# A change to a kernel

A Trainium2 kernel in raw Bass. Each change is traced through the code before it is run; then its result is given, and at the end why.

## The inputs

From the reference program:

~~~python
D_MODEL = 1024
BATCH = 1
SEQ = 256
DEPTH = 2
GRID_W = 64
CTX_LEN = 256
N_MIXERS = 2
N_ATTN_LAYERS = (DEPTH + N_MIXERS - 1) // N_MIXERS
N_RET_LAYERS = DEPTH // N_MIXERS
HEAD_DIM = 64
N_HEADS = D_MODEL // HEAD_DIM
N_KV_HEADS = N_HEADS // 4
GQA_GROUP = N_HEADS // N_KV_HEADS
WINDOW = 128
ATTN_BLOCK = 128
ATTN_PROJ = (N_HEADS + 2 * N_KV_HEADS) * HEAD_DIM
RET_HEADS = D_MODEL // 256
RET_QK_DIM = D_MODEL // RET_HEADS
RET_V_DIM = 2 * D_MODEL // RET_HEADS
RET_VWIDTH = 2 * D_MODEL
RET_CHUNK = 128
RET_PROJ = 2 * D_MODEL + 2 * RET_VWIDTH
D_FF = -(-8 * D_MODEL // (3 * 256)) * 256
ROPE_BASE = 10000.0
EPS = 1e-6
NEG_INF = -1e30
CHUNK = 64
WIN_CHUNKS = WINDOW // CHUNK
BAND = (WIN_CHUNKS + 1) * CHUNK
ATTN_WIDTH = D_MODEL // 2
N_Q_HEADS = ATTN_WIDTH // HEAD_DIM
N_KV_HEADS_2 = N_Q_HEADS // 4
KV_WIDTH = N_KV_HEADS_2 * HEAD_DIM
LRU_WIDTH = D_MODEL
LRU_BLOCKS = 16
LRU_BLOCK = LRU_WIDTH // LRU_BLOCKS
CONV_WIDTH = 4
LRU_C = 8.0
N_MEM = 256
def setup_inputs(seed=0):
    out = dict(first_inputs(seed))
    for name, value in second_inputs(seed + 1).items():
        if name != "x":
            out[name + "_2"] = value
    return out
def setup_inputs(seed=0):
    import zlib
    import numpy as np
    out = dict(_drawn_inputs(seed))
    spreads = {}
    factors = {'norm1_g': 6.348,
     'norm2_g': 5.336,
     'attn_q_norm': 8.0,
     'attn_k_norm': 8.0,
     'attn_sink': 8.0,
     'ret_gn_g': 8.0,
     'gate_bias_2': 3.754,
     'attn_sinks_2': 200.0,
     'lru_ba_2': 64.0,
     'lru_bx_2': 200.0,
     'mem_norm_2': 8.0,
     'ffn1_norm_2': 8.0,
     'w_attn_out_2': 12.498,
     'conv_w_2': 7.709,
     'conv_b_2': 64.0,
     'lru_wa_2': 8.0,
     'lru_wx_2': 24.435,
     'lru_lambda_2': 8.0,
     'ffn2_norm_2': 8.0,
     'w_lru_out_2': 2.852}
    for name, (base, spread) in spreads.items():
        noise = np.random.default_rng([zlib.crc32(name.encode()), seed]).standard_normal(out[name].shape)
        drawn = base * np.exp(spread * noise) if base else spread * noise
        out[name] = jnp.asarray(drawn.astype(out[name].dtype))
    for name, factor in factors.items():
        out[name] = (out[name] * factor).astype(out[name].dtype)
    return out
~~~

## The kernel

This version passes the check below. Parts that the changes do not touch are left out, as marked.

~~~python
from contextlib import ExitStack
import numpy as np
import concourse.bass as bass
from concourse import mybir
F32 = mybir.dt.float32
F32R = mybir.dt.float32r
ALU = mybir.AluOpType
ACT = mybir.ActivationFunctionType
P = 128
D = 1024
DC = D // P
S = 256
FF = 2816
FC = FF // P
COLS = 256
KCH = 4
SLOTS = 4
# ... lines 18 to 21 left out
RH, RQ, RV = 4, 256, 512
# ... lines 23 to 32 left out
        half = axis // 2
# ... lines 34 to 65 left out
class Job:
    def __init__(self, unit_chunks, ends, iters, acts_from=0):
# ... lines 68 to 70 left out
        self.body = len(unit_chunks)
        self.per = len(ends)
        self.unit0 = self.block0 = self.unit_step = self.block_step = 0
        assert self.body % SLOTS == 0 and self.per % 2 == 0
    def unit(self, l, it, p):
        return self.unit0 + p + it * self.body + (l * self.unit_step if self.unit_step else 0)
# ... lines 77 to 82 left out
    def loaded(self, l, it, p):
        return 16 * (self.unit0 // SLOTS + p // SLOTS + 1) + it * (16 * self.body // SLOTS) \
            + (l * (16 * self.unit_step // SLOTS) if self.unit_step else 0)
def columns(k_chunks, n):
    per_block = [KCH] * (k_chunks // KCH) + ([k_chunks % KCH] if k_chunks % KCH else [])
    blocks = 2
    while len(per_block) * blocks % SLOTS:
# ... lines 90 to 93 left out
SECOND = ["gua", "dna", "memk", "memv", "xr", "yr", "q", "kvlru", "gates", "cq", "lru_out", "attn_out",
          "mem_out", "w_out", "gub", "dnb"]
def plan():
    two = lambda n: columns(DC, n)
    jobs = {
# ... lines 99 to 103 left out
        "attn_out": columns(4, D), "lru_out": two(D), "mem_out": columns(4, D), "w_out": two(D),
# ... lines 105 to 107 left out
    for name in FIRST + SECOND:
# ... lines 109 to 111 left out
        u += jobs[name].iters * jobs[name].body
# ... lines 113 to 121 left out
def side_unit(k):
    first = JOBS[SIDE[0]]
    name = SIDE[0] if k < first.body * first.iters else SIDE[1]
    k -= 0 if name == SIDE[0] else first.body * first.iters
    return name, k // JOBS[name].body, k % JOBS[name].body
SIDE_UNITS = sum(JOBS[n].body * JOBS[n].iters for n in SIDE)
# ... lines 128 to 133 left out
        name, it, p = side_unit(k)
# ... lines 135 to 155 left out
def build(nc, a, out, const_at):
    J = JOBS
    st = ExitStack()
    with st:
# ... lines 160 to 163 left out
        raw = sb("raw", [P, SLOTS, KCH, COLS])
        w_hi = sb("w_hi", [P, SLOTS, KCH, COLS], F32R)
        w_lo = sb("w_lo", [P, SLOTS, KCH, COLS], F32R)
        xT = sb("xT", [P, DC, 2 * S])
        h_hi = sb("h_hi", [P, DC, 2 * S], F32R)
        h_lo = sb("h_lo", [P, DC, 2 * S], F32R)
# ... lines 170 to 236 left out
        z_hi = h_hi[:].rearrange("p c (u t) -> p (c u) t", u=2)
        z_lo = h_lo[:].rearrange("p c (u t) -> p (c u) t", u=2)
        acc = st.enter_context(nc.psum_tensor("acc", [P, 2, 2, 512], F32))
        wk = st.enter_context(nc.psum_tensor("wk", [P, 4, 512], F32))
# ... lines 241 to 245 left out
        load = [sem(f"load{k}") for k in range(SLOTS)]
# ... lines 247 to 271 left out
        swp_ok, rot_ok, rope_ok = sem("swp_ok"), sem("rot_ok"), sem("rope_ok")
        dx_in, dx_e, dc_e, d_ok, rs_ok, rp_ok, ro_ok = [sem(k) for k in ("dx_in", "dx_e", "dc_e", "d_ok", "rs_ok", "rp_ok", "ro_ok")]
        dx_a, bn_ok, mv_ok, gs_ok, gr_ok, y_ok, yt_ok, z_ok, zh_ok, z_done = [sem(k) for k in (
            "dx_a", "bn_ok", "mv_ok", "gs_ok", "gr_ok", "y_ok", "yt_ok", "z_ok", "zh_ok", "z_done")]
        cur_ok, conv_ok, xch_ok, xc_ok, zero_ok = [sem(k) for k in ("cur_ok", "conv_ok", "xch_ok", "xc_ok", "zero_ok")]
        e2_ok, cl_ok, mu_ok, gx_ok, b_ok, scan_ok, lru_ok, lruh_ok, lru_done = [sem(k) for k in (
            "e2_ok", "cl_ok", "mu_ok", "gx_ok", "b_ok", "scan_ok", "lru_ok", "lruh_ok", "lru_done")]
        vt_ok, v2_ok, bias_ok = sem("vt_ok"), sem("v2_ok"), sem("bias_ok")
        sum2_ok, mg_ok, mgh_ok, mg_done = [sem(k) for k in ("sum2_ok", "mg_ok", "mgh_ok", "mg_done")]
        soft_ok, pad_ok, z_part = [sem(k) for k in ("soft_ok", "pad_ok", "z_part")]
        fin_t, fin_ok, stored = sem("fin_t"), sem("fin_ok"), sem("stored")
        def const(name):
            o, n = const_at[name]
            return a["shape_constants"][:, o:o + n]
        def chunks(w, k0, nk):
            return w[k0 * P:(k0 + nk) * P, :].rearrange("(k p) n -> p k n", p=P)
        def groups_first():
            gs = []
            for h in range(HEADS):
                for ctx in range(2):
                    half = slice(64 * (h % 2), 64 * (h % 2) + 64)
                    keys = slice(S, 2 * S) if ctx else slice(0, 2 * S)
                    tiles = range(2, 4) if ctx else range(4)
                    gs.append(dict(
                        q=[qk[half, h // 2, ctx * S + r * P:ctx * S + (r + 1) * P] for r in range(2)],
                        k=k_dup[half, h // GROUP, keys], nk=keys.stop - keys.start,
                        mask=[window[:, r, keys] for r in range(2)], sink=sinks[:, h:h + 1], scale=HD ** -0.5,
                        v=[v_tok[:, t, 64 * (h // GROUP):64 * (h // GROUP) + 64] for t in tiles],
                        out=o_ps[h // 2 % 2][half, ctx * S:(ctx + 1) * S], pair=h // 2, last=(h % 2 and ctx),
                        probs=probs, probs_t=probs_t, acc=o_ps[h // 2 % 2][:, 0:2 * S],
                        hi=h_hi[:, h // 2, :], lo=h_lo[:, h // 2, :]))
            return gs
        def groups_window():
            gs = []
            for h in range(WH):
                half = slice(64 * (h % 2), 64 * (h % 2) + 64)
                gs.append(dict(
                    q=[q_2[half, h // 2, r * P:(r + 1) * P] for r in range(2)], k=k_d[half, h // 4, :], nk=S,
                    mask=[bias2[:, h % 2, r * S:(r + 1) * S] for r in range(2)], bias=True, sink=sink_l[:, h:h + 1],
                    scale=HD ** -0.5, v=[v_2[:, t, 64 * (h // 4):64 * (h // 4) + 64] for t in range(2)],
                    out=o_ps[h // 2 % 2][half, 0:S], pair=h // 2, last=h % 2, probs=probs2, probs_t=probs_t2,
                    acc=o_ps[h // 2 % 2][:, 0:S], hi=h_hi[:, h // 2, 0:S], lo=h_lo[:, h // 2, 0:S]))
            return gs
        def groups_memory():
            gs = []
            for h in range(MH):
                gs.append(dict(
                    q=[cq_2[:, h, r * P:(r + 1) * P] for r in range(2)], k=km[:, h, :], nk=S, mask=[nomask[:, :]] * 2,
                    sink=None, scale=P ** -0.5, v=[vm[:, t, P * h:P * h + P] for t in range(2)],
                    out=o_ps[h % 2][:, 0:S], pair=PAIRS_WIN + h, last=True, probs=probs2, probs_t=probs_t2, acc=o_ps[h % 2][:, 0:S],
                    hi=h_hi[:, 4 + h, 0:S], lo=h_lo[:, 4 + h, 0:S]))
            return gs
        def normed_in(n, half):
            return nf if not half else nf_c if isinstance(n, int) else nf_m
        def norm_sums(n, half):
            return wk[:, 2 if half else 3, 0:S]
        def attn_base(which, l):
            if which == "first":
                return 0, 0
            return ITEMS0 + l * (ITEMS_WIN + ITEMS_MEM), PAIRS0 + l * (PAIRS_WIN + PAIRS_MEM)
        T_LAG, N_LAG, O_LAG, H_LAG, L_LAG = 3, 2, 5, 7, 8
        def attn_steps(groups):
            return range(2 * len(groups) - 2 + L_LAG + 1)
# ... lines 335 to 344 stand in the diff
            def stream(name, src, l=None):
                job = J[name]
                def one(it):
                    for p in range(job.body):
                        sp.wait_ge(lo_done, job.unit(l, it, p) + 1)
                        s = src(l, it, p)
                        slot = raw[:, p % SLOTS]
                        dst = slot[:, 0:s.shape[1], :] if s.shape[2] == COLS else \
                            slot[:, 0:2, :].rearrange("p k n -> p (k n)").rearrange("p (c j) -> p c j", j=64)
                        sp.dma_start(dst, s).then_inc(load[p % SLOTS], 16)
                if job.iters == 1:
                    one(0)
                else:
                    with sp.Fori(0, job.iters) as it:
                        one(it)
            def plain(w, k_chunks, col0=0, n=None):
                per = -(-k_chunks // KCH)
                n = n or w.shape[-1]
                def src(l, it, p):
                    m = w if l is None else w[l]
                    b, u = divmod(p, per)
                    blocks = 2
                    while per * blocks % SLOTS:
                        blocks += 2
                    k0 = u * KCH
                    view = chunks(m, k0, min(KCH, k_chunks - k0))[:, :, col0:col0 + n]
                    wide = view[:, :, bass.ts(it, blocks * COLS)]
                    return wide[:, :, b * COLS:(b + 1) * COLS]
                return src
            def gate_up(gate, up):
                def src(l, it, p):
                    b, u = divmod(p, 2)
                    m = (gate, up)[b] if l is None else (gate, up)[b][l]
                    return chunks(m, u * KCH, KCH)[:, :, bass.ts(it, COLS)]
                return src
            sp.dma_start(ident[:, :], const("ident")).then_inc(in_prm0, 16)
            sp.dma_start(prm_rows[0:96, 0, :], a["ada_b"].rearrange("l (r f) -> (l r) f", f=P)).then_inc(in_prm0, 16)
            sp.dma_start(prm_rows[96:104, 0, :], a["c"].rearrange("l (r f) -> (l r) f", f=P)).then_inc(in_prm0, 16)
            sp.dma_start(prm_rows[104:112, 0, :], a["c_ctx"].rearrange("(r f) -> r f", f=P)).then_inc(in_prm0, 16)
            sp.dma_start(prm_rows[112:128, 0, :], a["norm1_g"].rearrange("l (r f) -> (l r) f", f=P)).then_inc(in_prm0, 16)
            stream("ada0a", plain(a["ada_w"][0], DC, 0, 2 * D))
            wqkv = a["attn_w_qkv"][0]
            stream("q0", plain(wqkv, DC, 0, D))
            stream("kv0", plain(wqkv, DC, D, 512))
            stream("ada0b", plain(a["ada_w"][0], DC, 2 * D, 4 * D))
            stream("ada1", plain(a["ada_w"][1], DC))
            stream("wo0", plain(a["attn_w_o"][0], DC))
            stream("gu0", gate_up(a["ffn_w_in"][0][:, 0:FF], a["ffn_w_in"][0][:, FF:2 * FF]))
            stream("dn0", plain(a["ffn_w_out"][0], FC))
            wr = a["ret_w_qkvg"][0]
            stream("rq", plain(wr, DC, 0, D))
            stream("rk", plain(wr, DC, D, D))
            stream("rv", plain(wr, DC, 2 * D, 2 * D))
            stream("rg", plain(wr, DC, 4 * D, 2 * D))
            stream("rwo", plain(a["ret_w_o"][0], 16))
            stream("gu1", gate_up(a["ffn_w_in"][1][:, 0:FF], a["ffn_w_in"][1][:, FF:2 * FF]))
            stream("dn1", plain(a["ffn_w_out"][1], FC))
            with sp.Fori(0, LAYERS2) as l:
                stream("gua", gate_up(a["ffn1_w_gate_2"], a["ffn1_w_up_2"]), l)
                stream("dna", plain(a["ffn1_w_down_2"], FC), l)
                stream("memk", plain(a["w_mem_kv_2"], DC, 0, 512), l)
                stream("memv", plain(a["w_mem_kv_2"], DC, 512, 512), l)
                w_in = a["w_in_2"]
                stream("xr", plain(w_in, DC, 768, D), l)
                stream("yr", plain(w_in, DC, 768 + D, D), l)
                def q_unit(l, it, p):
                    rows_l = w_in.rearrange("l k n -> (l k) n")[bass.ds(l * D + p % 2 * KCH * P, KCH * P), :]
                    return chunks(rows_l, 0, KCH)[:, :, p // 2 * COLS:(p // 2 + 1) * COLS]
                stream("q", q_unit, l)
                def kvlru(l, it, p):
                    if p < 2:
                        return chunks(w_in[l], p * KCH, KCH)[:, :, 512:768]
# ... lines 417 to 420 left out
                stream("lru_out", plain(a["w_lru_out_2"], DC), l)
# ... lines 422 to 431 left out
        def _(pool):
# ... lines 433 to 464 left out
            for n, name in enumerate(("ahead", "behind", "since")):
# ... lines 466 to 471 left out
            with pool.Fori(0, LAYERS2) as l:
                pool.wait_ge(xch_ok, 1 + l)
                pool.tensor_tensor(h_lo[:, :, S:2 * S], XC[:], h_hi[:, :, S:2 * S], ALU.subtract).then_inc(xc_ok, 1)
# ... lines 475 to 477 left out
                for h in range(WH):
                    if h == 2:
# ... lines 480 to 482 left out
                        pool.tensor_tensor(h_lo[:, :, S:2 * S], XC[:], h_hi[:, :, S:2 * S], ALU.subtract).then_inc(lru_done, 1)
# ... lines 484 to 489 left out
        def _(pe):
            def unit_ready(job, l, it, p):
                pe.wait_ge(lo_done, job.unit(l, it, p) + SLOTS + 1)
            def slot_free(job, l, it, b):
                pe.wait_ge(acc_free, job.block(l, it, b) + 1)
            def product(name, l=None, hi=h_hi, lo=h_lo, tok=slice(0, S), rows_of=None, needs=None, normed=None, squared=False):
                job = J[name]
                per = job.body // job.per
                def one(it):
                    for p in range(job.body):
                        b, u = divmod(p, per)
                        if u == 0:
                            slot_free(job, l, it, b)
# ... lines 503 to 505 left out
                        nk, s, last = job.unit_chunks[p], p % SLOTS, u == per - 1
                        tokens_major = rows_of if not callable(rows_of) else rows_of(b)
                        if tokens_major:
                            for n, r in enumerate(tokens_major):
                                packed = len(tokens_major) > 2
                                o = acc[:, b % 2, n // 2, (n % 2) * S:(n % 2) * S + S] if packed else acc[:, b % 2, n, 0:S]
                                for k in range(nk):
                                    x = slice(r * P, (r + 1) * P)
                                    kk = u * KCH + k
                                    for i, (xs, ws) in enumerate(((hi, w_hi), (hi, w_lo), (lo, w_hi))):
                                        mm = pe.matmul(o, xs[:, kk, x], ws[:, s, k, :],
                                                       start=(u == 0 and k == 0 and i == 0 and not (packed and n % 2)),
                                                       stop=(last and k == nk - 1 and i == 2), skip_group_check=packed)
                        else:
                            t = tok if not callable(tok) else tok(b)
                            for cb in range(2):
                                o = acc[:, b % 2, cb, 0:t.stop - t.start]
                                for k in range(nk):
                                    kk = u * KCH + k
                                    if normed is not None and cb == 0 and b == 0:
                                        pe.wait_ge(h_ok, normed + kk + 1)
                                    c = slice(cb * P, (cb + 1) * P)
                                    for i, (ws, xs) in enumerate(((w_hi, hi), (w_hi, lo), (w_lo, hi))):
                                        mm = pe.matmul(o, ws[:, s, k, c], xs[:, kk, t],
                                                       start=(u == 0 and k == 0 and i == 0),
                                                       stop=(last and k == nk - 1 and i == 2))
                        mm.then_inc(units_used, 1)
# ... lines 533 to 543 left out
            def modulation_unit(name, it, p):
                job = J[name]
                b, u = divmod(p, 2)
                if u == 0:
                    slot_free(job, None, it, b)
                unit_ready(job, None, it, p)
                for k in range(KCH):
                    for i, ws in enumerate((w_hi, w_lo)):
                        mm = pe.matmul(acc[0:4, b % 2, 0, 0:S], c_parts[:, u * KCH + k, :], ws[:, p % SLOTS, k, :],
                                       start=(u == 0 and k == 0 and i == 0), stop=(u == 1 and k == KCH - 1 and i == 1))
                mm.then_inc(units_used, 1)
# ... lines 555 to 559 left out
            def sum_squares(name, l, n):
                blocks = J[name].iters * J[name].per
                pe.wait_ge(sqb_ok, squared_before(name, l) + n + 1)
                for c in range(2):
                    mm = pe.matmul(wk[:, 3, 0:S], ones[:, :], sq_of[:, n % 2, c, :], start=(n == 0 and c == 0),
                                   stop=(n == blocks - 1 and c == 1))
                if n == blocks - 1:
                    mm.then_inc(ss_ok, 1)
            def norm(n, half, l=None):
                pe.wait_ge(sq_ok, n + 1 if l is None else 7 + l)
                src, dst = normed_in(n, half), norm_sums(n, half)
                for c in range(DC):
                    mm = pe.matmul(dst, ones[:, :], src[:, c, :], start=(c == 0), stop=(c == DC - 1))
                mm.then_inc(ss_ok, 1)
            def turn_in(src, s, banks):
                pe.wait_ge(s, 32)
                for g in range(4):
# ... lines 577 to 581 left out
                    for c in range(2):
                        for r in range(2):
                            f = r * D + (2 * g + c) * P
                            mm = pe.transpose(dst[:, c, r * P:(r + 1) * P], src[:, f:f + P], ident[:, :])
                    mm.then_inc(turned, 1)
            def attention(which, groups, l=None, beside=None, turns={}):
# ... lines 588 to 590 left out
                for i in attn_steps(groups):
                    if i < len(items):
                        g, r = items[i]
                        G = groups[g]
# ... lines 595 to 598 left out
                    if 0 <= j < len(items):
                        g, r = items[j]
                        G = groups[g]
# ... lines 602 to 604 left out
                        for t in range(G["nk"] // P):
                            mm = pe.transpose(pt_ps[j % 2][:, t * P:(t + 1) * P], G["probs"][:, j % 4, t * P:(t + 1) * P], ident[:, :])
                        for n, (name, c) in enumerate(turns.get(j, [])):
                            mm = turn_chunk(name, c, pt_ps[j % 2][:, S + 2 * n:S + 2 * n + 2])
                        mm.then_inc(t_ok, 1)
                    g = group_at(i, O_LAG, groups)
                    if g is not None:
                        G = groups[g]
# ... lines 613 to 616 left out
                        for t in range(tiles):
                            mm = pe.matmul(G["out"], G["v"][t], G["probs_t"][:, g % 2, t, :], start=(t == 0),
                                           stop=(t == tiles - 1), skip_group_check=True)
                        mm.then_inc(o_ok, 1)
# ... lines 621 to 627 left out
            def turn_parameters(dst, tiles):
                for t in tiles:
                    n = (P, CUR, CUR, PRM3)[t]
                    mm = pe.transpose(dst[:, t * P:t * P + n], prm_rows[0:n, t, :], ident[0:n, 0:n])
                mm.then_inc(prm_t, 1)
            turn_parameters(wk[:, 3], range(1))
            pe.wait_ge(c_lo_ok, 1)
            for it in range(2):
                for p in range(J["ada0a"].body):
# ... lines 637 to 639 left out
            with pe.Fori(2, J["ada0a"].iters) as it:
                for p in range(J["ada0a"].body):
# ... lines 642 to 645 left out
            for c in range(16):
                mm = turn_chunk("ada0a", c, wk[:, 0, 2 * c:2 * c + 2])
            mm.then_inc(ada_sum, 1)
# ... lines 649 to 651 left out
            both = slice(0, 2 * S)
# ... lines 653 to 687 left out
            def scores(h):
                pe.wait_ge(rope_ok, 8)
                for kt in range(4):
                    if h and kt % 2 == 0:
                        pe.wait_ge(rp_ok, 2 * (h - 1) + kt // 2 + 1)
                    for d in range(2):
                        mm = pe.matmul(wk[:, kt // 2, (kt % 2) * S:(kt % 2) * S + S], r_k[:, 2 * h + d, kt * P:(kt + 1) * P],
                                       r_q[:, 2 * h + d, :], start=(d == 0), stop=(d == 1))
                    if kt % 2:
                        mm.then_inc(rs_ok, 1)
            def values(h):
# ... lines 699 to 702 left out
                for r in range(2):
                    if h >= 2:
                        pe.wait_ge(y_ok, 2 * (h - 2) + r + 1)
                    for kt in range(4):
                        mm = pe.matmul(ro_ps[h % 2][r], r_p[:, kt, r * P:(r + 1) * P], r_v[:, kt, RV * h:RV * (h + 1)],
                                       start=(kt == 0), stop=(kt == 3))
                    mm.then_inc(ro_ok, 1)
            def turn_y(h):
                if h:
                    pe.wait_ge(z_ok, h)
                else:
                    pe.wait_ge(acc_free, J["rg"].done())
                for r in range(2):
                    pe.wait_ge(y_ok, 2 * h + r + 1)
                    for c in range(4):
                        o = ry_ps[h][c // 2][:, (c % 2) * S + r * P:(c % 2) * S + (r + 1) * P]
                        mm = pe.transpose(o, r_y[:, r, c * P:(c + 1) * P], ident[:, :])
                mm.then_inc(yt_ok, 1)
            for h in range(RH):
                scores(h)
                values(h)
                if h:
                    turn_y(h - 1)
            turn_y(RH - 1)
            pe.wait_ge(z_ok, RH - 1)
            product("rwo", hi=z_hi, lo=z_lo, needs=lambda u, b: (z_done, u + 1), squared=True)
            turn_in(rows, in_m, [wk[:, 0], wk[:, 1], wk[:, 2], wk[:, 0]])
            product("gu1", normed=8 * 6)
            product("dn1", hi=hid_hi, lo=hid_lo, needs=lambda u, b: (hid_ok, 11 + min(2 * u + 2, 11)), squared=True)
            mem = slice(S, 2 * S)
            with pe.Fori(0, LAYERS2) as l:
                n0 = NORMS1 + l * 4
                product("gua", l, normed=8 * NORMS1 + l * 32)
                norm(n0 + 1, 1, l)
                product("dna", l, hi=hid_hi, lo=hid_lo, needs=lambda u, b: (hid_ok, 22 + min(2 * u + 2, 11) + l * 22), squared=True)
                product("memk", l, tok=mem, needs=lambda u, b: (h_ok, 8 * (NORMS1 + 2) + l * 32))
                product("memv", l, rows_of=range(2, 4))
                product("xr", l, normed=8 * (NORMS1 + 2) + l * 32)
                product("yr", l)
                product("q", l)
                job = J["kvlru"]
                slot_free(job, l, 0, 0)
                slot_free(job, l, 0, 1)
                for p in range(2):
                    unit_ready(job, l, 0, p)
                    for cb in range(2):
                        for k in range(KCH):
                            for i, (ws, xs) in enumerate(((w_hi, h_hi), (w_hi, h_lo), (w_lo, h_hi))):
                                mm = pe.matmul(acc[:, cb, 0, 0:S], ws[:, p, k, cb * P:(cb + 1) * P], xs[:, p * KCH + k, 0:S],
                                               start=(p == 0 and k == 0 and i == 0), stop=(p == 1 and k == KCH - 1 and i == 2))
                    mm.then_inc(units_used, 1)
                pe.wait_ge(xc_ok, 1 + l)
                for p in range(2, 4):
                    unit_ready(job, l, 0, p)
                    wh, wl = w_diag[:, p - 2, 0], w_diag[:, p - 2, 1]
                    for c in range(DC):
                        b = 2 * (p - 1) + c // 4
                        if c % 4 == 0:
                            slot_free(job, l, 0, b)
                        o = acc[:, b % 2, (c % 4) // 2, (c % 2) * S:(c % 2) * S + S]
                        for i, (w, x) in enumerate(((wh, h_hi), (wh, h_lo), (wl, h_hi))):
                            mm = pe.matmul(o, w[:, c * P:(c + 1) * P], x[:, c, mem], start=(i == 0), stop=(i == 2))
                    mm.then_inc(units_used, 1)
                product("gates", l)
                pe.wait_ge(acc_free, J["kvlru"].done(l))
                for r in range(2):
                    mm = pe.transpose(wk[:, 3, r * P:(r + 1) * P], v_T[:, r * P:(r + 1) * P], ident[:, :])
                mm.then_inc(vt_ok, 1)
                product("cq", l)
                pe.wait_ge(acc_free, J["cq"].done(l))
# ... lines 773 to 794 stand in the diff
                product("mem_out", l, hi=h_hi[:, 4:8, :], lo=h_lo[:, 4:8, :])
                product("w_out", l, tok=mem, needs=lambda u, b: (mg_done, 2 * u + 2 + l * 4), squared=True)
                product("gub", l, normed=8 * (NORMS1 + 3) + l * 32)
                product("dnb", l, hi=hid_hi, lo=hid_lo, needs=lambda u, b: (hid_ok, 33 + min(2 * u + 2, 11) + l * 22), squared=True)
            pe.wait_ge(nf_ok, 8 * (NORM_LAST + 1))
            for r in range(2):
                for c in range(DC):
                    g = 2 * r + c // 4
                    mm = pe.transpose(wk[:, g, (c % 4) * P:(c % 4 + 1) * P] if g < 3 else acc[:, 0, 0, (c % 4) * P:(c % 4 + 1) * P],
                                      nf[:, c, r * P:(r + 1) * P], ident[:, :])
                    if c % 4 == 3:
                        mm.then_inc(fin_t, 1)
        @block.scalar
        def _(act):
            def split(job, l, it, p):
                s, nk = p % SLOTS, job.unit_chunks[p]
                act.wait_ge(load[s], job.loaded(l, it, p))
                act.wait_ge(units_used, job.unit(l, it, p) + 1)
                act.copy(w_hi[:, s, 0:nk, :], raw[:, s, 0:nk, :]).then_inc(hi_done, 1)
            def split_diag(job, l, p):
                act.wait_ge(load[p], job.loaded(l, 0, p))
                act.wait_ge(zero_ok, 1 + l)
                src = raw[:, p, 0:2, :].rearrange("p k n -> p (k n)").rearrange("p (c j) -> p c j", j=64)
                dst = w_diag[:, p - 2, 0].rearrange("p (c j) -> p c j", j=P)
                act.copy(dst[0:64, :, 0:64], src[0:64])
                act.copy(dst[64:128, :, 64:128], src[64:128]).then_inc(hi_done, 1)
            def block_done(job, l, it, b):
                act.wait_ge(units_used, job.unit(l, it, job.ends[b]) + SLOTS + 1)
            def ending(job, e):
                return [b for b in range(job.per) if job.ends[b] == e]
            def step(name, evac, l, it, p):
                job = J[name]
                if name == "kvlru" and p >= 2:
                    split_diag(job, l, p)
                else:
                    split(job, l, it, p)
            def evacuate(name, evac, l, it, e):
                for b in ending(J[name], e):
                    if evac:
                        block_done(J[name], l, it, b)
                        evac(l, it, b)
            def head(name, l=None, prev=None, prev_evac=None):
                for p in range(LAG):
                    step(name, None, l, 0, p)
                    if prev:
                        evacuate(prev, prev_evac, l, J[prev].iters - 1, J[prev].body + p - LAG)
            def rest(name, evac, l=None, table=None, between=()):
                job = J[name]
                if table:
                    act.preload_act_table(table)
                for p in range(LAG, job.body):
                    step(name, evac, l, 0, p)
                    evacuate(name, evac, l, 0, p - LAG)
                def one(it):
                    for p in range(job.body):
                        step(name, evac, l, it, p)
                        if p < LAG:
                            evacuate(name, evac, l, it - 1, job.body + p - LAG)
                        else:
                            evacuate(name, evac, l, it, p - LAG)
                for n, other in enumerate(between):
                    if n:
                        one(n)
                    other()
# ... lines 859 to 862 left out
            def tail(prev, evac, l=None):
                for p in range(LAG):
                    evacuate(prev, evac, l, J[prev].iters - 1, J[prev].body + p - LAG)
            def squares(n, half, x_from):
                t = slice(half * S, half * S + S)
# ... lines 868 to 878 left out
            def deviations(n, half, shift=None, split_out=True, layer=0, between=None):
                t = slice(half * S, half * S + S)
# ... lines 881 to 885 left out
                if split_out:
                    for c in range(DC):
                        act.wait_ge(nf_ok, n * 8 + c + 1)
                        if shift is not None:
                            act.activation(h_hi[:, c, t], src[:, c, :], ACT.Identity, bias=mod[:, layer, shift * 8 + c, half:half + 1])\
                                .then_inc(nh_ok, 1)
                        else:
                            act.copy(h_hi[:, c, t], src[:, c, :]).then_inc(nh_ok, 1)
                        if between:
                            between(c)
            def attention(which, groups, l=None, beside=None, turns={}):
# ... lines 897 to 900 left out
                for i in attn_steps(groups):
                    if beside:
                        beside(i)
                    if i < len(items):
                        g, r = items[i]
                        G = groups[g]
# ... lines 907 to 915 left out
                    if 0 <= j < len(items):
                        g, r = items[j]
                        G = groups[g]
# ... lines 919 to 922 left out
                        for n, (name, c) in enumerate(turns.get(j, [])):
# ... lines 924 to 998 left out
            def gates_e(l, it, b):
                for cb in range(2):
                    col = cur[:, bass.ts(it, 4)][:, 2 * b + cb:2 * b + cb + 1]
                    ins = act.activation(gates[:, bass.ts(it, 4), :][:, 2 * b + cb, :], acc[:, b, cb, 0:S], ACT.Sigmoid, bias=col)
# ... lines 1003 to 1022 left out
            def mem_out(l, it, b):
                act.wait_ge(mg_ok, 1 + b + l * 4)
                act.copy(h_hi[:, 2 * b:2 * b + 2, S:2 * S], gates[:, 2 * b:2 * b + 2, :]).then_inc(mgh_ok, 1)
# ... lines 1026 to 1117 left out
            with act.Fori(0, LAYERS2) as l:
# ... lines 1119 to 1137 left out
                act.copy(h_hi[:, :, S:2 * S], XC[:]).then_inc(xch_ok, 1)
# ... lines 1139 to 1154 left out
                act.copy(h_hi[:, :, S:2 * S], XC[:]).then_inc(lruh_ok, 1)
                rest("cq", cq_e, l)
                head("lru_out", l, "cq", cq_e)
                def recurrence_out(i):
                    for k in range(OUT_UNITS + LAG):
                        it, p = divmod(k, J["lru_out"].body)
                        if k >= LAG and split_step(k) == i:
                            if k < OUT_UNITS:
                                step("lru_out", None, l, it, p)
                            else:
                                step("attn_out", None, l, 0, k - OUT_UNITS)
                attention("second", groups_window() + groups_memory(), l, recurrence_out)
# ... lines 1167 to 1182 left out
        def _(dve):
            def split(job, l, it, p):
                s, nk = p % SLOTS, job.unit_chunks[p]
                dve.wait_ge(hi_done, job.unit(l, it, p) + 1)
                dve.tensor_tensor(w_lo[:, s, 0:nk, :], raw[:, s, 0:nk, :], w_hi[:, s, 0:nk, :], ALU.subtract).then_inc(lo_done, 1)
# ... lines 1188 to 1193 left out
            def block_done(job, l, it, b):
                dve.wait_ge(units_used, job.unit(l, it, job.ends[b]) + SLOTS + 1)
# ... lines 1196 to 1208 left out
            def head(name, l=None, prev=None, prev_evac=None):
                for p in range(LAG):
                    step(name, l, 0, p)
                    if prev:
                        evacuate(prev, prev_evac, l, J[prev].iters - 1, J[prev].body + p - LAG)
            def rest(name, evac, l=None, between=()):
                job = J[name]
                for p in range(LAG, job.body):
                    step(name, l, 0, p)
                    evacuate(name, evac, l, 0, p - LAG)
                def one(it):
                    for p in range(job.body):
                        step(name, l, it, p)
                        if p < LAG:
                            evacuate(name, evac, l, it - 1, job.body + p - LAG)
                        else:
                            evacuate(name, evac, l, it, p - LAG)
                for n, other in enumerate(between):
# ... lines 1227 to 1233 left out
            def tail(prev, evac, l=None):
                for p in range(LAG):
                    evacuate(prev, evac, l, J[prev].iters - 1, J[prev].body + p - LAG)
            def norm(n, half, gain_of, shift=None, split_out=True, layer=0, between=None):
                t = slice(half * S, half * S + S)
# ... lines 1239 to 1244 left out
                def low(c):
                    dve.wait_ge(nh_ok, n * 8 + c + 1)
                    if shift is not None:
                        dve.scalar_tensor_tensor(h_lo[:, c, t], nf_n[:, c, :], mod[:, layer, shift * 8 + c, half:half + 1], h_hi[:, c, t],
                                                 ALU.add, ALU.subtract).then_inc(h_ok, 1)
                    else:
                        dve.tensor_tensor(h_lo[:, c, t], nf_n[:, c, :], h_hi[:, c, t], ALU.subtract).then_inc(h_ok, 1)
# ... lines 1252 to 1259 left out
            def attention(which, groups, l=None, beside=None):
# ... lines 1261 to 1263 left out
                for i in attn_steps(groups):
                    if i < len(items):
                        g, r = items[i]
                        G = groups[g]
# ... lines 1268 to 1298 left out
                    if g is not None and groups[g]["last"]:
                        G = groups[g]
# ... lines 1301 to 1311 left out
            def residual(layer, gate, both, bpi):
                def evac(l, it, b):
                    x = xT[:, bass.ts(it, 2 * bpi), :]
                    for cb in range(2):
                        for half in range(2 if both else 1):
                            t = slice(half * S, half * S + S)
                            col = mod[:, layer, bass.ds(gate * 8 + it * 2 * bpi + 2 * b + cb, 1), half]
                            ins = dve.scalar_tensor_tensor(x[:, 2 * b + cb, t], acc[:, b % 2, cb, t], col, x[:, 2 * b + cb, t],
# ... lines 1320 to 1348 left out
            def branch(i):
                job = J[("attn_out", "lru_out", "mem_out")[i]]
                def evac(l, it, b):
# ... lines 1352 to 1358 left out
                    if i == 2:
# ... lines 1360 to 1363 left out
                        dve.tensor_tensor(h_lo[:, 2 * b:2 * b + 2, S:2 * S], bb(0), h_hi[:, 2 * b:2 * b + 2, S:2 * S],
# ... lines 1365 to 1383 left out
            dve.memset(smx[:], 0.0).then_inc(lo_done, SLOTS)
            dve.memset(snm[:], 0.0).then_inc(units_used, SLOTS)
# ... lines 1386 to 1548 left out
            with dve.Fori(0, LAYERS2) as l:
# ... lines 1550 to 1553 left out
                                .rearrange("p o h -> p (o h)")).then_inc(cur_ok, 1)
                dve.wait_ge(cur_ok, 3 + l * 3)
                def gain_in(col):
                    return lambda c: cur[:, col + c:col + c + 1]
                norm(n0, 0, gain_in(FFN1_N), between=lambda c: step("gua", l, 0, c // 2 - 1) if c in (2, 4, 6) else None)
                rest("gua", gate_up("gua", S, 22), l)
                head("dna", l, "gua", gate_up("gua", S, 22))
                norm(n0 + 1, 1, gain_in(MEM_N))
                rest("dna", residual2(0.5, 2), l)
                head("memk", l, "dna", residual2(0.5, 2))
                dve.memset(w_diag[:].bitcast(F32), 0.0).then_inc(zero_ok, 1)
                rest("memk", None, l)
                head("memv", l, "memk", None)
                norm(n0 + 2, 0, gain_in(MIX_N))
                rest("memv", None, l)
                head("xr", l, "memv", None)
                rest("xr", None, l)
                head("yr", l, "xr", None)
                def conv(w):
                    for c in range(DC):
                        src, tap = XR[:, c, 1 + w:1 + w + S], cur[:, CONV_W + 8 * w + c:CONV_W + 8 * w + c + 1]
                        if w == 0:
                            ins = dve.tensor_scalar(XC[:, c, :], src, tap, cur[:, CONV_B + c:CONV_B + c + 1], ALU.mult, ALU.add)
                        else:
                            dve.wait_ge(conv_ok, 8 * (w - 1) + c + 1 + l * 32)
                            ins = dve.scalar_tensor_tensor(XC[:, c, :], src, tap, XC[:, c, :], ALU.mult, ALU.add)
                        ins.then_inc(conv_ok, 1)
                dve.memset(XR[:, :, 0:4], 0.0).then_inc(pad_ok, 1)
                dve.wait_ge(pad_ok, 1 + l)
                dve.wait_ge(acc_free, J["xr"].done(l))
                conv(0)
                rest("yr", None, l, [lambda: conv(1), lambda: conv(2)])
                head("q", l, "yr", None)
                conv(3)
                rest("q", None, l)
                head("kvlru", l, "q", None)
                rest("kvlru", None, l)
                head("gates", l, "kvlru", None)
                def clamp():
                    dve.wait_ge(e2_ok, 8 + l * 16)
                    dve.tensor_scalar(XR[:, :, 0:S], XR[:, :, 0:S], 1.0, None, ALU.min).then_inc(cl_ok, 1)
                def multiply():
                    dve.wait_ge(mu_ok, 1 + l)
                    dve.memset(XR[:, :, 0:1], 1.0).then_inc(b_ok, 1)
                    dve.wait_ge(b_ok, 1 + l * 2)
                    dve.wait_ge(gx_ok, 1 + l)
                    dve.tensor_tensor(GI[:], GI[:], XR[:, :, 0:S], ALU.mult).then_inc(b_ok, 1)
                def scan():
                    dve.wait_ge(e2_ok, 16 + l * 16)
                    dve.wait_ge(b_ok, 2 + l * 2)
                    for c in range(DC):
                        dve.tensor_tensor_scan(XR[:, c, 0:S], R[:, c, :], GI[:, c, :], 0.0, ALU.mult, ALU.add).then_inc(scan_ok, 1)
                rest("gates", None, l, [lambda: None, clamp, multiply, scan])
                head("cq", l, "gates", None)
                dve.wait_ge(vt_ok, 1 + l)
                dve.tensor_copy(v_2[:].rearrange("p r n -> p (r n)"), wk[:, 3, 0:S]).then_inc(v2_ok, 1)
                rest("cq", None, l)
                head("lru_out", l, "cq", None)
                def recurrence_out(i):
                    for k in range(OUT_UNITS + LAG):
                        it, p = divmod(k, J["lru_out"].body)
                        if k >= LAG and split_step(k) == i:
                            if k < OUT_UNITS:
# ... lines 1617 to 1623 stand in the diff
                rest("attn_out", branch(0), l)
                head("mem_out", l, "attn_out", branch(0))
                rest("mem_out", branch(2), l)
                head("w_out", l, "mem_out", branch(2))
                rest("w_out", residual2(1.0, 2), l)
                head("gub", l, "w_out", residual2(1.0, 2))
                norm(n0 + 3, 0, gain_in(FFN2_N))
                rest("gub", gate_up("gub", S, 33), l)
                head("dnb", l, "gub", gate_up("gub", S, 33))
                rest("dnb", residual2(0.5, 2), l)
                tail("dnb", residual2(0.5, 2), l)
            norm(NORM_LAST, 0, lambda c: prm[:, 3, FINAL_N + c:FINAL_N + c + 1], split_out=False)
            for g in range(4):
                dve.wait_ge(fin_t, g + 1)
                dve.tensor_copy(rows[:, g * 512:(g + 1) * 512], wk[:, g, :] if g < 3 else acc[:, 0, 0, :]).then_inc(fin_ok, 1)
INS = ["x", "c", "ctx", "c_ctx", "ada_w", "ada_b", "norm1_g", "norm2_g", "ffn_w_in", "ffn_w_out", "attn_w_qkv",
       "attn_q_norm", "attn_k_norm", "attn_sink", "attn_w_o", "ret_w_qkvg", "ret_decay_logit", "ret_gn_g", "ret_w_o",
       "mem_2", "ffn1_norm_2", "ffn1_w_gate_2", "ffn1_w_up_2", "ffn1_w_down_2", "mix_norm_2", "w_in_2", "gate_bias_2",
       "attn_sinks_2", "w_attn_out_2", "conv_w_2", "conv_b_2", "lru_wa_2", "lru_ba_2", "lru_wx_2", "lru_bx_2",
       "lru_lambda_2", "w_lru_out_2", "mem_norm_2", "w_mem_kv_2", "w_mem_out_2", "w_out_2", "ffn2_norm_2",
       "ffn2_w_gate_2", "ffn2_w_up_2", "ffn2_w_down_2", "final_norm_2"]
def kernel(**inputs):
    import concourse.bacc as bacc
    from concourse.bass_utils import run_bass_kernel_spmd
    nc = bacc.Bacc("TRN2", target_bir_lowering=False, num_devices=1)
    table, const_at = shape_constants()
    arrays, aps = {}, {}
    for name in INS + ["shape_constants"]:
        data = table if name == "shape_constants" else np.ascontiguousarray(inputs[name])
        arrays[f"in_{name}_dram"] = data
        aps[name] = nc.dram_tensor(f"in_{name}_dram", data.shape, mybir.dt.from_np(data.dtype), kind="ExternalInput").ap()
    out = nc.dram_tensor("out_0_dram", (1, S, D), F32, kind="ExternalOutput").ap()
    build(nc, aps, out, const_at)
    r = run_bass_kernel_spmd(nc, [arrays], core_ids=[0])
    return r.results[0]["out_0_dram"]
~~~

## The check

Each version is built for the chip and then run in the instruction-level simulator with its race detector on. The run must end, and the outputs must be finite and agree with the reference within bounds. A version can fail by a data race, a semaphore race, a deadlock, NaN or inf, wrong values, a read of memory that it has not written, or a refusal by the build. The simulator fills memory that was never written with NaN and refuses most reads of bytes that still belong to an earlier tile.

## Change 1, to the kernel above

~~~diff
--- before.py
+++ after.py
@@ -335,10 +335,8 @@
         def group_at(i, lag, groups):
             return (i - lag) // 2 if (i - lag) % 2 == 0 and 0 <= (i - lag) // 2 < len(groups) else None
         OUT_UNITS = J["lru_out"].body * J["lru_out"].iters
-        def out_step(k):
-            return 4 * k
         def split_step(k):
-            return min(max(out_step(k - SLOTS) + 1, 0), out_step(OUT_UNITS) - 1)
+            return min(max(4 * (k - SLOTS) + 3, 0), 4 * OUT_UNITS - 2)
         block = st.enter_context(nc.Block())
         @block.sync
         def _(sp):
@@ -773,22 +771,22 @@
                 pe.wait_ge(lru_done, 1 + l)
                 pe.wait_ge(v2_ok, 1 + l)
                 def recurrence_out(i):
-                    for k in range(OUT_UNITS):
-                        if out_step(k) != i:
-                            continue
-                        job, (it, p) = J["lru_out"], divmod(k, J["lru_out"].body)
-                        b, u = divmod(p, 2)
-                        if u == 0:
-                            slot_free(job, l, it, b)
+                    k, quarter = divmod(i + 1, 4)
+                    job, (it, p) = J["lru_out"], divmod(k, J["lru_out"].body)
+                    (b, u), (cb, half) = divmod(p, 2), divmod(quarter, 2)
+                    if u == 0 and quarter == 0:
+                        slot_free(job, l, it, b)
+                    if quarter == 0:
                         unit_ready(job, l, it, p)
-                        for cb in range(2):
-                            o, c = acc[:, b % 2, 0, cb * S:(cb + 1) * S], slice(cb * P, (cb + 1) * P)
-                            for kc in range(KCH):
-                                for n, (ws, xs) in enumerate(((w_hi, h_hi), (w_hi, h_lo), (w_lo, h_hi))):
-                                    mm = pe.matmul(o, ws[:, p % SLOTS, kc, c], xs[:, u * KCH + kc, mem],
-                                                   start=(u == 0 and cb == 0 and kc == 0 and n == 0),
-                                                   stop=(u == 1 and kc == KCH - 1 and n == 2), skip_group_check=True)
+                    o, c = acc[:, b % 2, 0, cb * S:(cb + 1) * S], slice(cb * P, (cb + 1) * P)
+                    for k in range(half * KCH // 2, (half + 1) * KCH // 2):
+                        for n, (ws, xs) in enumerate(((w_hi, h_hi), (w_hi, h_lo), (w_lo, h_hi))):
+                            mm = pe.matmul(o, ws[:, p % SLOTS, k, c], xs[:, u * KCH + k, mem],
+                                           start=(u == 0 and cb == 0 and k == 0 and n == 0),
+                                           stop=(u == 1 and k == KCH - 1 and n == 2), skip_group_check=True)
+                    if quarter == 3:
                         mm.then_inc(units_used, 1)
+                recurrence_out(-1)
                 attention("second", groups_window() + groups_memory(), l, recurrence_out)
                 _, pair0 = attn_base("second", l)
                 product("attn_out", l, needs=lambda u, b: (o_done, pair0 + PAIRS_WIN + (PAIRS_MEM if b else 0)))
@@ -1617,7 +1615,7 @@
                                 step("lru_out", l, it, p)
                             else:
                                 step("attn_out", l, 0, k - OUT_UNITS)
-                        if k < OUT_UNITS and p % 2 and out_step(k) + 1 == i:
+                        if k < OUT_UNITS and p % 2 and min(4 * k + 3, 4 * OUT_UNITS - 2) == i:
                             block_done(J["lru_out"], l, it, p // 2)
                             branch(1)(l, it, p // 2)
                 attention("second", groups_window() + groups_memory(), l, recurrence_out)
~~~

### Trace

1. The hunks in order.
 - Hunk 1 removes `out_step`. `split_step(k)` goes from `min(max(4*(k-4)+1,0), 4*OUT_UNITS-1)` to `min(max(4*(k-4)+3,0), 4*OUT_UNITS-2)`. This moves the ACT and DVE splits (w_hi, w_lo, raw, hi_done, lo_done).
 - Hunk 2 is on PE. A whole `lru_out` unit every fourth step becomes a quarter unit on every step, plus one call `recurrence_out(-1)` before the attention. It touches PSUM `acc[:, b % 2, 0, :]`, w_hi, w_lo, h_hi/h_lo columns S:2S, acc_free, lo_done and units_used.
 - Hunk 3 moves the DVE evacuation `branch(1)` from step 4k+1 to `min(4 * k + 3, 4 * OUT_UNITS - 2)`. It touches units_used, the acc reads and acc_free.

2. Unit and step counts. `lru_out` is `two(D)`, which is `columns(8, 1024)`: per_block is [4, 4] and blocks is 2, so the body is 4. Two blocks of 256 columns per trip give iters = 2, so OUT_UNITS = 8, or 32 quarters. The groups are 8 window heads plus 4 memory heads, 12 in all. `attn_steps` is range(2*12 - 2 + 8 + 1) = range(31), so i = 0..30. With the extra call i = -1, `i + 1` covers 0..31, exactly 32 quarters. The first gives k=0 quarter 0, a middle one (i=14) k=3 quarter 3, and the last (i=30) k=7 quarter 3. No unit is lost and there is no k=8. PE's call of `beside` lies in left-out lines, but ACT's printed loop calls it once for each i. The argument of the PE call is taken to be the same.

3. Name reuse. `k, quarter = divmod(i + 1, 4)` is followed by `for k in range(half * KCH // 2, (half + 1) * KCH // 2)`. Does the inner k spoil the unit index? `it, p, b, u` are computed before the loop, and nothing after it reads the unit k; `if quarter == 3` uses quarter. Closed. Half 0 gives chunks 0 and 1, half 1 gives 2 and 3. `u * KCH + k` reaches 7, within DC = 8.

4. Accumulation bits. Both cb halves, 256 fp32 each, share one 2 KiB bank. The Trainium skill's PSUM page says a first_mm clears bits over the whole bank on the quadrants written, and that a later group on disjoint columns finds clear bits and overwrites.
 - Quarter order is (cb0, chunks 0,1), (cb0, chunks 2,3), (cb1, chunks 0,1), (cb1, chunks 2,3). `start=(u == 0 and cb == 0 and k == 0 and n == 0)` fires once per block, in quarter 0 of the even unit.
 - The first cb1 matmul is in quarter 2 with bits clear on columns 256..511, so it overwrites. Unit u=1 has no start and adds to both.
 - Could an attention matmul between quarters clear this bank? Old units u=0 and u=1 were already split by four attention steps, but quarters of one cb now split too. The attention tensors' placement is left out. A start in this bank would already have destroyed the u=0 sum that was held open from step 0 to step 4. The new holes fall within a block that was open anyway, except that the open interval now also starts one step earlier and covers the steps after u=1 starts. Block 0 is live from i=-1 to DVE step 7, where it was 0 to 5.

5. Is something else using `acc[:, b % 2, 0]` in the added time? In the old schedule block 0 used acc[:,0,0] over steps 0..5, block 1 used acc[:,1,0] over 8..13, block 2 used acc[:,0,0] over 16..21, and block 3 used acc[:,1,0] over 24..29. The attention's scores and transposes repeat with a period of a few steps over buffers of two or four. A bank used by the attention would have met those intervals too. Closed as far as the printed lines allow.

6. Release of weights. `mm.then_inc(units_used, 1)` sits only in quarter 3, on the last matmul. Matmuls complete in program order by the TensorE page, so the count covers all four quarters. `unit_ready` in quarter 0 precedes all reads, and slot `p % SLOTS` cannot be overwritten before units_used rises. Total increments stay 8 per layer.

7. ACT splits. New steps: k=3 gives 0, k=4 gives 3, k=5 gives 7, 6 gives 11, 7 gives 15, 8 gives 19, 9 gives 23, 10 gives 27, and k=11 would give 30. LAG is left out; for LAG of 3 or 4 each k from LAG up has exactly one step within 0..30. `act.wait_ge(units_used, job.unit(l, it, p) + 1)` with a base of SLOTS needs unit k-4 complete. PE finishes it at i = 4(k-4)+2, one step earlier. The old pair was 4(k-4)+1 against 4(k-4), the same one-step distance. For a capped k=11 at step 30, unit 7 ends at PE step 30 itself, which step 9 examines.

8. PE waits. Quarter 0 of unit k runs at i = 4k-1. Unit 4 at i=15 needs the split of ACT/DVE step 3; unit 7 at i=27 needs step 15. Units 0 to 2 at i = -1, 3, 7 come from `head("lru_out", ...)` or step 0. `slot_free`: k=0 and k=2 need cq blocks, and `pe.wait_ge(acc_free, J["cq"].done(l))` stands before. k=4 at i=15 needs block 0, evacuated at DVE step 7. k=6 at i=23 needs block 1, evacuated at DVE step 15. All sources of units 3 to 7 lie eight or more steps back.

9. DVE evacuation. Units 1, 3, 5, 7 give steps 7, 15, 23, and min(31, 30) = 30. `block_done` needs unit k, complete at PE steps 6, 14, 22, 30. The last is a wait on the same step: can PE step 30 wait on DVE step 30?
 - At i=30 the PE has no score (30 ≥ 24) and no transpose (j = 27 ≥ 24). `group_at(30, 5)` is None as 25 is odd. Only quarter 3 remains, without a wait.
 - PE steps 28 and 29 have no score, transpose or output product either; the last output product is at 2*11+5 = 27. DVE has issued those inputs by then. No cycle, with `beside` first or last in a step.
 - If k=11 is split at 30, ACT waits for its load and for PE. DVE's loop meets k=7's evacuation before k=11, and neither needs the other in reverse.

10. Operand lifetime. The matmuls read h_hi/h_lo columns S:2S up to i=30. `pe.wait_ge(lru_done, 1 + l)` stands before the call at -1, so both halves are written. The attention writes columns 0:S only (`hi=h_hi[:, h // 2, 0:S]`, `h_hi[:, 4 + h, 0:S]`). The next writer of S:2S is `mem_out`, behind `mg_ok` from branch(2), after all lru_out blocks are evacuated. Closed.

11. After the attention. `product("attn_out")` block 0 needs lru_out block 2 (DVE step 23, formerly 21); block 1 needs block 3 (step 30, formerly 29). Evacuations and splits still all come before the code after the attention, so no ordering which that code gained through them becomes weaker. DVE still does blocks 0..3 of branch(1) before `rest("attn_out", branch(0), l)`. The body of `branch` is partly left out, but its call order and arguments are unchanged.

12. Weighing. The riskiest new access is the final block: DVE at step 30 reads a bank that PE finishes at step 30. `block_done` orders it, and the empty PE step 30 keeps it free of a cycle. The sum split over quarters keeps its single start and matmul order, so values should not change. What remains is unseen PSUM aliasing and the unseen place of PE's `beside` call. The forecast is a pass.

Verdict before the run: it passes the check (chance of passing: 90 in 100).

### Result

The version passed the check.

## Why change 1 passed

A near version deadlocked:

~~~text
DeadlockException: Deadlock detected!
simulate(): machine quiescent with 8 timeline(s) still parked — deadlock:
  Core 0: PE waits for ACT, ACT waits for PE.
  The program has branches, so an instruction said to be still to come may never run.
  Core 0: PE is stuck at I-9027 (RegisterAlu, just before kernel.py:527): acc_free (Sem107) is 203 and must be >= 204. ACT I-12306 (Activation, kernel.py:965) adds 1 on each pass of its loop, and ACT is stuck in that loop at I-13433; 60 more instructions would add to it.
[cut]
~~~

From that version to this one:

~~~diff
--- before.py
+++ after.py
@@ -337,5 +337,5 @@
         OUT_UNITS = J["lru_out"].body * J["lru_out"].iters
         def split_step(k):
-            return min(max(4 * (k - SLOTS + 1), 0), 4 * OUT_UNITS - 1)
+            return min(max(4 * (k - SLOTS) + 3, 0), 4 * OUT_UNITS - 2)
         block = st.enter_context(nc.Block())
         @block.sync
@@ -772,11 +772,10 @@
                 pe.wait_ge(v2_ok, 1 + l)
                 def recurrence_out(i):
-                    if i >= 4 * OUT_UNITS:
-                        return
-                    job, (it, p) = J["lru_out"], divmod(i // 4, J["lru_out"].body)
-                    (b, u), (cb, half) = divmod(p, 2), divmod(i % 4, 2)
-                    if i % 8 == 0:
+                    k, quarter = divmod(i + 1, 4)
+                    job, (it, p) = J["lru_out"], divmod(k, J["lru_out"].body)
+                    (b, u), (cb, half) = divmod(p, 2), divmod(quarter, 2)
+                    if u == 0 and quarter == 0:
                         slot_free(job, l, it, b)
-                    if i % 4 == 0:
+                    if quarter == 0:
                         unit_ready(job, l, it, p)
                     o, c = acc[:, b % 2, 0, cb * S:(cb + 1) * S], slice(cb * P, (cb + 1) * P)
@@ -786,6 +785,7 @@
                                            start=(u == 0 and cb == 0 and k == 0 and n == 0),
                                            stop=(u == 1 and k == KCH - 1 and n == 2), skip_group_check=True)
-                    if i % 4 == 3:
+                    if quarter == 3:
                         mm.then_inc(units_used, 1)
+                recurrence_out(-1)
                 attention("second", groups_window() + groups_memory(), l, recurrence_out)
                 _, pair0 = attn_base("second", l)
@@ -1616,5 +1616,5 @@
                             else:
                                 step("attn_out", l, 0, k - OUT_UNITS)
-                        if k < OUT_UNITS and p % 2 and min(4 * k + 4, 4 * OUT_UNITS - 1) == i:
+                        if k < OUT_UNITS and p % 2 and min(4 * k + 3, 4 * OUT_UNITS - 2) == i:
                             block_done(J["lru_out"], l, it, p // 2)
                             branch(1)(l, it, p // 2)
~~~

The place most easily broken is the end of the schedule. `attn_steps` returns `range(2 * len(groups) - 2 + L_LAG + 1)`. With 12 groups this is 31 steps, i = 0..30, while 8 `lru_out` units make 32 quarters. The passing version maps `divmod(i + 1, 4)` and calls `recurrence_out(-1)` first, so i = -1..30 covers all 32. The cap `4 * OUT_UNITS - 2` = 30 keeps the last evacuation inside the range, and it would do the same for a split of k=11 if `LAG` were 4.

The near version maps i directly. Its last quarter needs i = 31, which never comes. So unit 7 never reaches its `mm.then_inc(units_used, 1)`. The evacuation of block 3, capped at `4 * OUT_UNITS - 1` = 31, is never emitted either. A split of k=11 would be lost in the same way, but it exists only if `LAG` is 4. The printed `step("gua", l, 0, c // 2 - 1)` for c in (2, 4, 6) does units 0 to 2 before `rest("gua", ...)`, which points to `LAG` = 3 and a last split of k=10 at step 28.

That fits the message: PE stuck with `acc_free` at 203 of 204, ACT waiting for PE. The exact pair is only likely, since ACT's own wait is cut, and so is any account of DVE. The deciding rule is from the code: each step-indexed action must fall on an emitted step. A semaphore then waits only for increments that exist.

The trace in hindsight. Steps 2 and 9 decided it: step 2 counts 31 steps plus the call at -1 against 32 quarters, and step 9 tests the capped step 30. Recounts agree: last output product at 27, evacuations at 7, 15, 23, 30, split of k=10 at 27. The split of k=11 at 30 is conditional in the trace and likely does not exist. 

Step 5 rests on a guess about the attention's unseen PSUM placement ("a period of a few steps"). Steps 2, 7 and 9 rest on left-out lines for PE's `beside` call and `LAG`, and step 11 on part of `branch`. The pass settles those doubts for the simulator. A chip run is not run.

To carry over. When work is spread over the steps of another loop, compare its number of pieces with the steps really emitted, and check that every capped step for splits and evacuations is one of them.
